# A change to a kernel

A Trainium2 kernel in raw Bass. Each change is traced through the code before it is run; then its result is given, and at the end why.

## The inputs

From the reference program:

~~~python
D_MODEL = 1024
BATCH = 1
SEQ = 256
DEPTH = 2
DEC_BATCH = 8
DEC_SEQ = 8
PAST_LEN = 2048
PAGE_SIZE = 128
MIX_WIDTH = D_MODEL
A_WIDTH = MIX_WIDTH // 2
B_WIDTH = MIX_WIDTH - A_WIDTH
CHUNK_A = 128
A_HEADS = 4
A_HEAD_DIM = A_WIDTH // A_HEADS
B_EXPAND = 128
B_HEADS = B_WIDTH // B_EXPAND
B_DK = B_EXPAND
B_DV = B_WIDTH // B_HEADS
B_QK = B_HEADS * B_DK
CHUNK_B = 64
IN_COLS = 2 * A_WIDTH + 2 * B_QK + 2 * B_WIDTH
SPLITS = [A_WIDTH, 2 * A_WIDTH, 2 * A_WIDTH + B_QK, 2 * A_WIDTH + 2 * B_QK, 2 * A_WIDTH + 2 * B_QK + B_WIDTH]
D_FF = 2816
N_EXPERTS = 8
TOP_K = 2
N_DENSE = (DEPTH + 1) // 2
N_MOE = DEPTH // 2
ALPHA = (2.0 * DEPTH) ** 0.25
BETA = (8.0 * DEPTH) ** -0.25
LN_EPS = 1e-5
RMS_EPS = 1e-6
kernel_name = "hymba_gmlp_hgrn2_deepnorm_adaln_moe_step"
_drawn_inputs = setup_inputs
def setup_inputs(seed: int = 0) -> dict:
    key = jax.random.key(seed)
    ks = jax.random.split(key, 32)
    def nrm(k, shape, scale):
        return jax.random.normal(k, shape, jnp.float32) * scale
    d = D_MODEL
    gate_offset = jnp.concatenate([jnp.zeros((2 * d,), jnp.float32), jnp.ones((d,), jnp.float32),
                                   jnp.zeros((2 * d,), jnp.float32), jnp.ones((d,), jnp.float32)])
    return {
        'x_prompt': nrm(ks[0], (BATCH, SEQ, d), 1.0),
        'x_sample': nrm(ks[1], (DEC_BATCH, DEC_SEQ, d), 1.0),
        'state_hgrn': nrm(ks[2], (DEPTH, DEC_BATCH, B_HEADS, B_DK, B_DV), 0.5),
        'c_prompt': nrm(ks[3], (BATCH, d), 1.0),
        'c_sample': nrm(ks[4], (DEC_BATCH, d), 1.0),
        'w_ada': nrm(ks[5], (DEPTH, d, 6 * d), 0.2 * d ** -0.5),
        'b_ada': nrm(ks[6], (DEPTH, 6 * d), 0.02) + gate_offset,
        'w_in': nrm(ks[7], (DEPTH, d, IN_COLS), d ** -0.5),
        'w_out': nrm(ks[8], (DEPTH, MIX_WIDTH, d), BETA * MIX_WIDTH ** -0.5),
        'a_ln_w': 1.0 + nrm(ks[9], (DEPTH, A_WIDTH), 0.02),
        'a_ln_b': nrm(ks[10], (DEPTH, A_WIDTH), 0.02),
        'a_ws': nrm(ks[11], (DEPTH, A_HEADS, CHUNK_A, CHUNK_A), CHUNK_A ** -0.5),
        'a_bs': 1.0 + nrm(ks[12], (DEPTH, A_HEADS, CHUNK_A), 0.02),
        'lb_logits': nrm(ks[13], (DEPTH, B_QK), 0.5),
        'b_norm_w': 1.0 + nrm(ks[14], (DEPTH, B_DV), 0.02),
        'ln1_w': 1.0 + nrm(ks[15], (DEPTH, d), 0.02),
        'ln1_b': nrm(ks[16], (DEPTH, d), 0.02),
        'ln2_w': 1.0 + nrm(ks[17], (DEPTH, d), 0.02),
        'ln2_b': nrm(ks[18], (DEPTH, d), 0.02),
        'w_ff_gate': nrm(ks[19], (N_DENSE, d, D_FF), d ** -0.5),
        'w_ff_up': nrm(ks[20], (N_DENSE, d, D_FF), d ** -0.5),
        'w_ff_down': nrm(ks[21], (N_DENSE, D_FF, d), BETA * D_FF ** -0.5),
        'w_router': nrm(ks[22], (N_MOE, d, N_EXPERTS), d ** -0.5),
        'e_gate': nrm(ks[23], (N_MOE, N_EXPERTS, d, D_FF), d ** -0.5),
        'e_up': nrm(ks[24], (N_MOE, N_EXPERTS, d, D_FF), d ** -0.5),
        'e_down': nrm(ks[25], (N_MOE, N_EXPERTS, D_FF, d), BETA * D_FF ** -0.5),
    }
def setup_inputs(seed=0):
    import zlib
    import numpy as np
    out = dict(_drawn_inputs(seed))
    spreads = {}
    factors = {'a_ln_w': 8.018, 'a_ln_b': 8.204, 'a_bs': 4.836, 'b_norm_w': 6.038}
    for name, (base, spread) in spreads.items():
        noise = np.random.default_rng([zlib.crc32(name.encode()), seed]).standard_normal(out[name].shape)
        drawn = base * np.exp(spread * noise) if base else spread * noise
        out[name] = __import__('jax').numpy.asarray(drawn.astype(out[name].dtype))
    for name, factor in factors.items():
        out[name] = (out[name] * factor).astype(out[name].dtype)
    return out
~~~

## The kernel

This version passes the check below. Parts that the changes do not touch are left out, as marked.

~~~python
from contextlib import ExitStack
import concourse.bass as bass
from concourse import mybir
ALU = mybir.AluOpType
ACT = mybir.ActivationFunctionType
AX = mybir.AxisListType
F32 = mybir.dt.float32
F32R = mybir.dt.float32r
I32 = mybir.dt.int32
P = 128
class Signal:
    def __init__(self, sem, per=1, base=0):
        self.sem, self.per, self.base = sem, per, base
    def at(self, turn, i=0):
        return turn * self.per + (self.base + i + 1)
def hybrid_trunk(nc, x_prompt, x_sample, state_hgrn, c_prompt, c_sample, w_ada, b_ada, w_in, w_out,
# ... lines 17 to 19 left out
    D = x_prompt.shape[2]
    TP = x_prompt.shape[1]
    NB, DS = x_sample.shape[0], x_sample.shape[1]
    TS = NB * DS
    T = TP + TS
    DEPTH = w_ada.shape[0]
    KD = D // P
# ... lines 27 to 33 left out
    NC = 1 + NB
# ... lines 35 to 40 left out
    CW = 256
    SLOT = KD * CW
    NFC = DFF // CW
    LEVELS = [64, 32, 16, 8, 4, 2, 1]
    NL = len(LEVELS) + 1
    DIAG, FINAL = 0, NL - 1
    assert TP == 2 * P and D == NFC * 0 + KD * P and DEPTH == 2 and DFF % CW == 0 and DS == 8
    WIN_ORDER = [6, 7, 4, 5, 8, 9, 2, 3, 0, 1, 10, 11]
    ADA_A = 2 * KD * P // CW
    NADA = 6 * D // CW
    NWIN = len(WIN_ORDER)
    NWO = D // CW
    RAW, SPL = 4, 3
# ... lines 54 to 61 left out
    for e in range(NE):
        for b in range(NEB):
            MOE_ORDER += [(e, "gate", b, i) for i in range(parts[b])]
# ... lines 65 to 75 left out
    split_keys = [("win", 0, c) for c in WIN_ORDER] + [("wout", 0, c) for c in range(NWO)]
    split_keys += [(k, 0, c) for k, c in FFN_ORDER]
    split_keys += [("win", 1, c) for c in WIN_ORDER] + [("wout", 1, c) for c in range(NWO)]
    split_index = {key: i for i, key in enumerate(split_keys)}
    NSPLIT = len(split_keys)
    NALL = DEPTH * NADA
# ... lines 82 to 98 stand in the diff
    for w in range(NWIN - 2):
        n = sum(c for (v, _), c in GROUPS.items() if v == w + 2)
# ... lines 101 to 112 stand in the diff
    for key in order:
        if key[1] < (NWIN if key[0] == "w" else NEARLY):
            s = key[1] % 2 if key[0] == "w" else 2 + key[1] % 4
        else:
            s, ring = ring % RAW, ring + 1
# ... lines 118 to 121 left out
    RAW_USES = times[:RAW]
    MOE_RAW0 = ring
    assert NR % SPL == 0 and NR % RAW == 0 and all(w % CW == 0 for _, w in EB)
    with ExitStack() as ctx:
        def sb(name, shape, dt=F32, c=ctx):
            return c.enter_context(nc.sbuf_tensor(name, shape, dt))
        def signal(name, per=1, base=0):
            return Signal(ctx.enter_context(nc.semaphore(name)), per, base)
        raw = sb("raw_ring", [P, RAW, SLOT])
# ... lines 131 to 133 left out
        ident = sb("ident", [P, P])
        ones = sb("ones", [P, P])
# ... lines 136 to 151 left out
        nmean = wide[:, 0:T]
# ... lines 153 to 213 left out
            before = sb("before", [P, P], c=c2)
# ... lines 215 to 237 left out
        banks = ctx.enter_context(nc.psum_tensor("bank", [P, 8, 512], F32))
        bank = [banks[:, i, :] for i in range(8)]
# ... lines 240 to 249 left out
        raw_in = [signal(f"raw_in{i}") for i in range(RAW + 2)]
        hi_ready = signal("hi_ready")
        lo_ready = signal("lo_ready")
# ... lines 253 to 259 stand in the diff
        act_link = signal("act_link")
# ... lines 261 to 275 left out
        D_ready = signal("D_ready", NL)
        E_ready = signal("E_ready", NL)
# ... lines 278 to 322 left out
        stat_act = signal("stat_act", 2 * 5)
# ... lines 324 to 336 left out
        rt_mm = signal("rt_mm")
# ... lines 338 to 378 left out
        TQ = T // 4
        LN_SUM = 1.0 / (32.0 * D)
        QUARTER_SUMS, MEAN_SUMS, ROOT_ROWS = range(3)
        SUMS_COPIED, MEAN_SQUARED, ROOTED, MEAN_COPIED, ROOT_COPIED = range(5)
# ... lines 383 to 407 left out
            return tiled((e_gate if kind == "gate" else e_up)[0, e])[:, k0:k0 + nk, c0:c0 + w]
# ... lines 409 to 418 left out
        def _(sp):
# ... lines 420 to 427 left out
            sp.dma_start(crow[1:NC, :], c_sample).then_inc(crow_in.sem, 16)
# ... lines 429 to 440 left out
            def expert_load(i, before_it):
                e, kind, b, part = MOE_ORDER[i]
                s = moe_raw(i)
                if before_it is None:
                    sp.wait_ge(ada_used.sem, NALL - RAW + i + 1)
                else:
                    sp.wait_ge(lo_ready.sem, before_it)
# ... lines 448 to 457 left out
            for n, (half, t) in enumerate((half, t) for half in range(2) for t in range(NT)):
                t0, nt = TILES[t]
                cols = slice(D // 2 * half, D // 2 * (half + 1))
                if n < RAW:
                    sp.wait_ge(raw_in[n].sem, rounds * (16 * NR // RAW) + 16 * (RAW_USES[n] + 1))
# ... lines 463 to 467 left out
        def _(pool):
# ... lines 469 to 509 left out
            for l in range(DEPTH):
# ... lines 511 to 528 left out
                if l == 0:
                    pool.wait_ge(ada_used.sem, NEARLY)
# ... lines 531 to 534 left out
                pool.wait_ge(lvl_done.sem, lvl_done.at(l, NL - 1))
# ... lines 536 to 573 left out
        def chunk_end(key):
            kind, l, c = key
            if kind == "win":
                w = WIN_ORDER.index(c)
                tiles = sum(NT if WIN_ORDER[v] // 2 in (1, 4) else 2 for v in range(w + 1))
# ... lines 579 to 581 left out
            if kind == "gate":
                return g_mm.sem, g_mm.at(c, 1)
            if kind == "up":
                return u_mm.sem, u_mm.at(c, 1)
            return d_mm.sem, d_mm.at(c, KD - 1)
# ... lines 587 to 595 stand in the diff
            return (0, 7, 3, 4)[f] if p == 0 else 0
        def score_rows(i, t):
# ... lines 598 to 609 left out
        def _(pe):
# ... lines 611 to 619 left out
            def ada(i, turn=True):
                w = slot_as(loaded(pe, ("ada", i)), "ada")
# ... lines 622 to 628 stand in the diff
                b = bank[ada_bank(p)]
                for kk in range(KD // 2):
                    for g in range(4):
                        last = pe.matmul(b[32 * g:32 * g + 32, 0:P], cT[:, KD // 2 * half + kk, :], w[:, kk, g * P:(g + 1) * P],
                                         start=(half == 0 and kk == 0), stop=(half == 1 and kk == KD // 2 - 1))
                last.then_inc(ada_used.sem, 1)
                if turn and half == 1 and p - adas[0] == 1:
                    ada_turn()
# ... lines 637 to 643 stand in the diff
                    ada(i)
            def split_chunk(key):
                i = split_index[key]
# ... lines 647 to 652 left out
            def win_first(l):
                parts_ = [(split_chunk(("win", l, WIN_ORDER[w])), w, m) for w in range(2) for m in range(2)]
                for kk in range(KD):
                    if kk % 2 == 0:
                        pe.wait_ge(h_lo.sem, h_lo.at(l, kk // 2))
                    for (wh, wl), w, m in parts_:
                        cols = slice(m * P, (m + 1) * P)
                        last = split_mm(bank[1 + 2 * w + m][:, 0:T], act_hi[:, kk, :], act_lo[:, kk, :],
                                        wh[:, kk, cols], wl[:, kk, cols], kk == 0, kk == KD - 1)
# ... lines 662 to 668 stand in the diff
            def win(l, w):
                wh, wl = split_chunk(("win", l, WIN_ORDER[w]))
                tok = WIN_ORDER[w] // 2 in (1, 4)
                for m in range(NT if tok else 2):
# ... lines 673 to 676 left out
                    for kk in range(KD):
                        if tok and m == 2:
                            if kk:
                                pe.matmul(b[0:TS, 0:CW], act_hi[:, kk, TP:T], wl[:, kk, :], start=False, stop=False)
                            last = pe.matmul(b[:, 0:CW], stack_r[:, kk, :], wh[:, kk, :], start=(kk == 0), stop=(kk == KD - 1))
                            if kk == 0:
                                pe.matmul(b[0:TS, 0:CW], act_hi[:, kk, TP:T], wl[:, kk, :], start=False, stop=False)
                        elif tok:
                            t0, n = TILES[m]
                            last = split_mm(b[0:n, 0:CW], act_hi[:, kk, t0:t0 + n], act_lo[:, kk, t0:t0 + n],
# ... lines 687 to 712 left out
            def shift(l, i):
                pe.wait_ge(z_ready.sem, z_ready.at(l, KD * i))
                pe.matmul(sum_banks(i)[0][:, 0:T], ones[:], xT[:, 0, :], start=True, stop=True).then_inc(sh_mm.sem, 1)
            def pair_sums(l, i, m):
                a = sum_banks(i)[0]
                if m == 0:
                    pe.wait_ge(sh_ready.sem, sh_ready.at(l, i))
                pe.wait_ge(dev_ready.sem, dev_ready.at(l, KD * i + m + 1))
                pe.wait_ge(sq_ready.sem, sq_ready.at(l, KD * i + m + 1))
                first, end = m == 0, m == KD - 2
                for j in range(2):
                    pe.matmul(a[32 * j:32 * j + 32, 0:T], ones[:, 0:32], xT[:, m + j, :], start=first, stop=end)
                for j in range(2):
                    last = pe.matmul(a[64 + 32 * j:96 + 32 * j, 0:T], ones[:, 0:32], lnx[:, j, :], start=first, stop=end)
                    last.then_inc(sq_used.sem, 1)
            def statistics(l, i):
                a, b = sum_banks(i)
                pe.wait_ge(stat_act.sem, stat_act.at(l, 5 * i + SUMS_COPIED))
                for c, rs in ((a, slice(0, 64)), (b, slice(64, 128))):
                    for j in range(4):
                        last = pe.matmul(c[32 * j:32 * j + 32, 0:TQ], ones[rs, 0:32], lnx[rs, 0, TQ * j:TQ * (j + 1)],
                                         start=True, stop=True)
                last.then_inc(stat_mm.sem, 1)
                pe.matmul(bank[3][:, 0:T], ones[0:64, :], lnx[0:64, 0, :], start=True, stop=True).then_inc(stat_mm.sem, 1)
            def spread_root(l, i):
                pe.wait_ge(stat_act.sem, stat_act.at(l, 5 * i + MEAN_COPIED))
# ... lines 739 to 747 stand in the diff
                    pe.wait_ge(x_in.sem, 16 * 2)
                if n >= 2:
                    pe.wait_ge(first_read.sem, n)
                for kk in range(4):
                    f0 = (4 * (n % 2) + kk) * P
                    last = pe.transpose(bank[1 + n % 2][:, kk * nt:(kk + 1) * nt], xtok[0:nt, t, f0:f0 + P],
                                        ident[0:nt, 0:nt])
# ... lines 755 to 757 left out
            for kk in range(KD):
                last = pe.transpose(bank[3][:, kk * NC:(kk + 1) * NC], crow[:, kk * P:(kk + 1) * P], ident[0:NC, 0:NC])
            last.then_inc(first_T.sem, 1)
            pe.wait_ge(first_read.sem, 1)
            for i in range(ADA_A):
                ada(i)
# ... lines 764 to 766 left out
                if i == 5:
                    pe.wait_ge(rows_in.sem, 16 * NROWS)
                    for l in range(DEPTH):
                        last = pe.transpose(bank[4][:, l * NV:(l + 1) * NV], vrow[:, l, :], ident[0:NV, 0:NV])
                    last.then_inc(first_T.sem, 1)
            ada_turn()
            for l in range(DEPTH):
                for w in range(NWIN):
                    if w == 0:
                        win_first(l)
                    elif w > 1:
                        win(l, w)
# ... lines 779 to 785 stand in the diff
                    if w == 4:
# ... lines 787 to 795 left out
                def mixing(t):
                    n = VTILES[t][2]
                    pe.wait_ge(vn_ready.sem, vn_ready.at(l, t))
# ... lines 799 to 805 stand in the diff
                    for h in range(H):
# ... lines 807 to 809 left out
                def turn_keys(t):
                    _, t0, n = VTILES[t]
                    pe.wait_ge(kd_scaled.sem, kd_scaled.at(l))
                    pe.wait_ge(P_read.sem, P_read.at(l, NL - 1))
                    for h in range(H):
                        last = pe.transpose(bank[3 + t][0:n, h * P:(h + 1) * P], k[:, h, t0:t0 + n], ident[:])
# ... lines 816 to 898 left out
                for j in range(2, KD):
# ... lines 900 to 902 left out
                    if j % 2:
                        pair_sums(l, 0, j - 3)
# ... lines 905 to 915 stand in the diff
                    for kk in range(KD):
                        if kk % 2 == 0:
                            pe.wait_ge(h_lo.sem, h_lo.at(0, 4 + kk // 2))
                        for n, ((wh, wl), b, done) in enumerate(first):
                            cols = slice(n % 2 * P, (n % 2 + 1) * P)
                            last = split_mm(bank[b][:, 0:T], act_hi[:, kk, :], act_lo[:, kk, :], wh[:, kk, cols], wl[:, kk, cols],
# ... lines 922 to 928 stand in the diff
                        if kind == "down":
                            pe.wait_ge(a_lo.sem, a_lo.at(c))
                            for m in range(KD):
# ... lines 932 to 934 left out
                                elif i >= 3:
# ... lines 936 to 943 left out
                                if c == NFC - 1 and m == 6:
                                    pair_sums(l, 1, 0)
                            continue
                        done, read, b0 = (g_mm, g_read, 1) if kind == "gate" else (u_mm, a_ready, 3)
                        for m in range(2):
                            pe.wait_ge(read.sem, read.at(c - 1, m))
                            for kk in range(KD):
                                last = split_mm(bank[b0 + m][:, 0:T], act_hi[:, kk, :], act_lo[:, kk, :],
# ... lines 952 to 963 stand in the diff
                if i >= 4:
                    pe.wait_ge(h2_lo.sem, i - 3)
                for kk in range(4):
                    for r0, r1, t0 in rows_of[t]:
                        last = pe.matmul(bank[1 + i % 4][r0:r1, kk * P:(kk + 1) * P], hf[:, 4 * half + kk, t0:t0 + r1 - r0],
                                         ident[:], start=True, stop=True)
                last.then_inc(h2_T.sem, 1)
            for a in range(4):
                pe.wait_ge(hp_ready.sem, hp_ready.at(DEPTH - 1, 4 + a))
# ... lines 973 to 982 stand in the diff
            pe.wait_ge(rt_row.sem, 1)
            for t in range(NT):
                for r0, r1, t0 in rows_of[t]:
                    last = pe.matmul(bank[5][r0:r1, 384 + t * NE:384 + (t + 1) * NE], lgT[:, t0:t0 + r1 - r0], ident[0:NE, 0:NE],
                                     start=True, stop=True)
            last.then_inc(rt_T.sem, 1)
            def places():
                pe.wait_ge(sel_ready.sem, 1)
                pe.wait_ge(consts.sem, 3 + DEPTH)
                for t, t0, n in VTILES:
                    for u in range(t):
                        pe.matmul(bank[6][:, t * NE:(t + 1) * NE], ones[:], sel[:, u, :], start=(u == 0), stop=False)
# ... lines 995 to 997 left out
                for t, t0, n in VTILES:
                    last = pe.matmul(bank[6][:, NT * NE:(NT + 1) * NE], ones[0:n, :], sel[0:n, t, :],
# ... lines 1000 to 1048 left out
            def turn(rd, e, b):
# ... lines 1050 to 1175 left out
        def _(act):
# ... lines 1177 to 1182 left out
            def make_hi(upto):
                while done[0] <= min(upto, NSPLIT - 1):
# ... lines 1185 to 1188 left out
                    act.activation(w_hi[:, i % SPL, :], slot, ACT.Copy).then_inc(hi_ready.sem, 1)
                    done[0] += 1
            def ada_rows(i):
                p, half = divmod(i, 2)
                if half == 0:
                    return
                act.wait_ge(ada_used.sem, i + 1)
                if p:
                    act.wait_ge(ada_T.sem, p)
                act.activation(ada_wide, bank[ada_bank(p)][:, 0:P], ACT.Copy).then_inc(ada_row.sem, 1)
            def squares(l, i, m):
                if m == 0:
                    act.wait_ge(sh_mm.sem, sh_mm.at(l, i))
                    act.activation(lnx[:, 2, :], sum_banks(i)[0][:, 0:T], ACT.Copy, scale=1.0 / P).then_inc(sh_ready.sem, 1)
# ... lines 1203 to 1205 left out
                    act.wait_ge(sq_used.sem, sq_used.at(l, KD * i + m - 2))
# ... lines 1207 to 1212 stand in the diff
                act.activation(lnx[:, 2, 0:TQ], a[:, 0:TQ], ACT.Square, scale=LN_SUM).then_inc(stat_act.sem, 1)
                act.wait_ge(stat_dve.sem, stat_dve.at(l, 2 * i + VARIANCE))
# ... lines 1215 to 1222 stand in the diff
                act.activation(tok_hi[:, t, 512 * half:512 * half + 512], bank[1 + i % 4][:, :], ACT.Copy).then_inc(h2_hi.sem, 1)
            def modulated(l, i, out):
                sh, sc = 3 * KD * i, 3 * KD * i + KD
                for a in range(4):
                    if (l, i) == (0, 0):
                        act.wait_ge(mod_read.sem, mod_read.at(0, 0))
# ... lines 1229 to 1239 left out
                    if (l, i) != (DEPTH - 1, 1):
                        ks = slice(2 * a, 2 * a + 2)
                        act.wait_ge(hp_ready.sem, hp_ready.at(l, 4 * i + a))
                        act.wait_ge(hs_ready.sem, hs_ready.at(l, 4 * i + a))
# ... lines 1244 to 1251 stand in the diff
                    act.wait_ge(raw_in[s].sem, rd * (16 * NR // RAW) + 16 * (RAW_USES[s] + i // RAW + 1))
                    if i >= SPL:
                        act.wait_ge(w_used.sem, w_used.at(rd, i - SPL))
                    act.activation(w_hi[:, (NSPLIT + i) % SPL, :], raw[:, s, :], ACT.Copy).then_inc(hi_ready.sem, 1)
            act.wait_ge(crow_in.sem, 16 * 2)
            act.activation(crow[:], crow[:], ACT.Silu).then_inc(crow_silu.sem, 1)
            for i in range(6):
                ada_rows(i)
            act.wait_ge(vec_ready.sem, 1)
            act.activation(lt[:, 2:4, :], lt[:, 0:2, :], ACT.Exp).then_inc(lt_exp.sem, 1)
            ada_rows(6)
            ada_rows(7)
            make_hi(0)
            evs = [0]
            for l in range(DEPTH):
                modulated(l, 0, hmix)
# ... lines 1268 to 1275 stand in the diff
                    what, half = WIN_ORDER[w] // 2, WIN_ORDER[w] % 2
                    for i in [j for kk in range(KD) for j in group_ada.get((0, kk), [])] if (l, w) == (0, 0) else []:
                        ada_rows(i)
# ... lines 1279 to 1281 left out
                    if w == NWIN - 1:
                        act.wait_ge(D_ready.sem, D_ready.at(l, FINAL))
                        act.activation(D_[:], D_[:], ACT.Exp).then_inc(E_ready.sem, 1)
                    for m in range(NT if what in (1, 4) else 2):
# ... lines 1286 to 1288 left out
                        if what in (1, 4):
                            t0, n = TILES[m]
                            dst = (vtok if what == 1 else itok)[0:n, m, half * CW:(half + 1) * CW]
                            src, func = b[0:n, 0:CW], ACT.Gelu if what == 1 and m < 2 else ACT.Copy
# ... lines 1293 to 1309 left out
                    if w == 2:
                        act.wait_ge(ws_T.sem, ws_T.at(l, 0))
                        act.activation(wsT[:].rearrange("p h t -> p (h t)"), bank[7][:, :], ACT.Copy).then_inc(ws_read.sem, 1)
                    if w == 1:
                        act.wait_ge(h_lo.sem, h_lo.at(l, 3))
                        act.activation(stack_r[:, :, 0:TS], act_hi[:, :, TP:T], ACT.Copy)
                        act.activation(stack_r[:, :, TS:2 * TS], act_lo[:, :, TP:T], ACT.Copy).then_inc(h_hi.sem, 1)
# ... lines 1317 to 1327 left out
                    if w == 8:
                        act.wait_ge(bias_in.sem, 16 * (l + 1))
                        act.activation(bsr[:], ws[0:2], ACT.Copy, scale=-1.0).then_inc(bias_hi.sem, 1)
# ... lines 1331 to 1333 left out
                for t, t0, n in VTILES:
                    act.wait_ge(kd_T.sem, kd_T.at(l, t))
                    act.activation(kd[0:n, t, :], bank[3 + t][0:n, :], ACT.Copy).then_inc(kd_ready.sem, 1)
                act.wait_ge(sp_mm.sem, sp_mm.at(l, 0))
                act.activation(kdsp[:, NT * AW:SLOT], bank[6][:, :], ACT.Copy).then_inc(sp_ready.sem, 1)
                act.wait_ge(mx_read.sem, mx_read.at(l, 2))
                act.activation(act_hi[:, 0:H, :], ug[:, 0:H, :], ACT.Copy).then_inc(mix_hi.sem, 1)
# ... lines 1341 to 1350 left out
                def mixed(t):
                    _, t0, n = VTILES[t]
                    act.wait_ge(ob_ready.sem, ob_ready.at(l, t))
                    act.activation(act_hi[:, H:2 * H, t0:t0 + n], ug[:, H:2 * H, t0:t0 + n], ACT.Copy).then_inc(mix_hi.sem, 1)
# ... lines 1355 to 1379 left out
                deviation(l, 0)
# ... lines 1381 to 1388 stand in the diff
                        for m in range(2):
# ... lines 1390 to 1397 left out
                        act.activation(dT_hi[c % 2].rearrange("p j t -> p (j t)"), aa[:, :], ACT.Copy).then_inc(a_hi.sem, 1)
# ... lines 1399 to 1404 left out
            act.wait_ge(rt_mm.sem, 1)
            act.activation(lgT[:], bank[5][0:NE, 0:T], ACT.Copy).then_inc(rt_row.sem, 1)
# ... lines 1407 to 1418 left out
            act.activation(spread[0:TS, 2, P - TS:P], ident[0:TS, 0:TS], ACT.Copy).then_inc(spread_ready.sem, 1)
            def gathered(rd, p, f):
                act.wait_ge(gx_mm.sem, gx_mm.at(rd, NF * p + f))
                act.activation(xg_hi[p % 2][:, 2 * f:2 * f + 2, :].rearrange("p k s -> p (k s)"),
                               bank[gather_bank(p, f)][:, :], ACT.Copy).then_inc(xg_hi_ready.sem, 1)
# ... lines 1424 to 1433 left out
            def turned(rd, e, b):
# ... lines 1435 to 1439 left out
                act.activation(aT_hi[:].rearrange("p j s -> p (j s)")[:, 0:w], bank[7][:, 0:w], ACT.Copy).then_inc(ea_hi.sem, 1)
# ... lines 1441 to 1449 left out
            def experts(rd):
# ... lines 1451 to 1454 left out
                for e in range(NE):
# ... lines 1456 to 1468 left out
                    for b in range(1, NEB):
# ... lines 1470 to 1482 left out
                        if b == 2:
# ... lines 1484 to 1488 left out
                            act.activation(GT[:, TP:T], bank[0][:, 2 * MW + P - TS:2 * MW + P], ACT.Copy).then_inc(GT_read.sem, 1)
# ... lines 1490 to 1506 left out
            for n in POOL_OUT:
# ... lines 1508 to 1511 left out
                act.activation(xtok[0:nt, t, cols], xtok[0:nt, t, cols], ACT.Copy, scale=fmv[0:nt, t, 3:4]).then_inc(f_by_rs.sem, 1)
        @block.vector
        def _(dve):
# ... lines 1515 to 1547 left out
            def deviation(l, i):
                dve.wait_ge(dev_ready.sem, dev_ready.at(l, KD * i + KD - 1))
                dve.wait_ge(stat_act.sem, stat_act.at(l, 5 * i + MEAN_SQUARED))
# ... lines 1551 to 1553 left out
                dve.wait_ge(stat_act.sem, stat_act.at(l, 5 * i + ROOTED))
                dve.reciprocal(nmean[:, 0:TQ], nmean[:, 0:TQ]).then_inc(stat_dve.sem, 1)
                dve.wait_ge(stat_act.sem, stat_act.at(l, 5 * i + MEAN_COPIED))
                for a in range(2):
                    minus_mean(l, i, a)
                dve.wait_ge(stat_act.sem, stat_act.at(l, 5 * i + ROOT_COPIED))
            def normalise(l, i, a):
# ... lines 1561 to 1563 left out
                dve.tensor_tensor(xT[:, ks, :], xT[:, ks, :], quarter(nmean[:], a), ALU.mult).then_inc(xn_ready.sem, 1)
                dve.wait_ge(xn_ready.sem, xn_ready.at(l, 4 * i + a))
            def modulate(l, i, out):
# ... lines 1567 to 1597 left out
                                             lnA[:, src, w0 + KD + kk:w0 + KD + kk + 1], ALU.mult, ALU.add)
                last.then_inc(x_ready.sem, 1)
# ... lines 1600 to 1606 stand in the diff
                    return
                sc = 4 * KD if part else KD
                ins = dve.tensor_scalar(modT[:, sc:sc + KD, :], modT[:, sc:sc + KD, :], 1.0, None, ALU.add)
                if (l, part) != (0, 0):
                    link(ins)
                    src, w0 = (l, V_LN1W) if part else (l - 1, V_LN2W)
                    w, b = (vecT[:, src, w0 + KD * j:w0 + KD * (j + 1)].unsqueeze(2).to_broadcast([P, KD, NC]) for j in range(2))
# ... lines 1614 to 1617 left out
                ins.then_inc(mod_read.sem, 1)
                dve.wait_ge(mod_read.sem, mod_read.at(l, part))
            def add_gated(m, b, gt, ready, read):
                dve.scalar_tensor_tensor(xT[:, m, 0:TP], b[:, 0:TP], modT[:, gt + m, 0:1], xT[:, m, 0:TP], ALU.mult, ALU.add)
                tmp = nmean[:, m % 2 * TS:(m % 2 + 1) * TS]
                dve.tensor_tensor(tmp.rearrange("p (b s) -> p b s", s=DS), b[:, TP:T].rearrange("p (b s) -> p b s", s=DS),
# ... lines 1624 to 1650 stand in the diff
            link(dve.tensor_tensor(lt[:, 4, :], l0, l1, ALU.max))
            link(dve.tensor_tensor(lt[:, 0, :], l0, lt[:, 4, :], ALU.subtract))
# ... lines 1653 to 1662 left out
            link(dve.tensor_tensor(lbv[:, 0, 0, :], lt[:, 2, :], lt[:, 2, :], ALU.subtract))
# ... lines 1664 to 1671 stand in the diff
                def take(i):
# ... lines 1673 to 1676 left out
                    for t, t0, n in VTILES[:3 if small else 2]:
                        mask = (ident[0:n, 0:n] if i == DIAG else lvl_mask[0:n, i - 1, 0:n]).bitcast(I32)
# ... lines 1679 to 1681 left out
                for w in range(NWIN):
                    make_lo(min(base + w + 2, base + NWIN - 1))
# ... lines 1684 to 1691 stand in the diff
                        for h in range(H):
# ... lines 1693 to 1705 left out
                    if w == NWIN - 1:
                        dve.wait_ge(E_ready.sem, E_ready.at(l, FINAL))
                        dve.tensor_tensor(k[:], k[:], D_[:], ALU.mult).then_inc(kd_scaled.sem, 1)
                    if 5 <= w < 9:
                        dve.wait_ge(proj_read.sem, proj_read.at(l, 10 + NT * (w - 5)))
                        c = WIN_ORDER[w - 1]
                        rows = (vtok if c // 2 == 1 else itok)[0:TS, 2, c % 2 * CW:(c % 2 + 1) * CW]
                        dve.tensor_tensor(rows, rows, low_rows, ALU.add).then_inc(tok_sum.sem, 1)
                    if w == 5:
# ... lines 1715 to 1722 stand in the diff
                        i = w - 4
# ... lines 1724 to 1727 left out
                        b4, d4 = blocks(bc, n, hb), blocks(D_, n, hb)
# ... lines 1729 to 1736 stand in the diff
                            dve.wait_ge(lvl_done.sem, lvl_done.at(l, i))
# ... lines 1738 to 1742 left out
                    if w == NWIN - 2:
                        dve.wait_ge(Z_ready.sem, Z_ready.at(l, NL - 2))
# ... lines 1745 to 1877 left out
                if l == 0:
# ... lines 1879 to 1918 left out
                    make_lo(at[("gate", 1)])
                    for c in range(NFC - 1):
# ... lines 1921 to 1928 stand in the diff
                        if c < NFC - 2:
                            make_lo(at[("gate", c + 2)])
# ... lines 1931 to 1941 left out
            def tokens_low(i):
                half, t = H2[i]
                cols = slice(512 * half, 512 * half + 512)
                r0 = TS if t == 2 else 0
# ... lines 1946 to 1954 stand in the diff
            link(dve.tensor_copy(lg[:, 0], bank[5][:, 384:384 + NT * NE].rearrange("p (t e) -> p t e", e=NE)))
# ... lines 1956 to 2028 left out
            def scattered(rd, e, m):
                dve.wait_ge(sc_mm.sem, sc_mm.at(rd, KD * e + m))
                b = bank[scatter_bank(e, m)]
                if e == NE - 1:
                    gt = 5 * KD + m
                    dve.scalar_tensor_tensor(xT[:, m, 0:TP], b[:, 0:TP], modT[:, gt, 0:1], xT[:, m, 0:TP], ALU.mult, ALU.add)
                    dve.tensor_tensor(accT[:, m, TP:T].rearrange("p (b s) -> p b s", s=DS), b[:, TP:T].rearrange("p (b s) -> p b s", s=DS),
                                      modT[:, gt, 1:NC].unsqueeze(2).to_broadcast([P, NB, DS]), ALU.mult).then_inc(sc_read.sem, 1)
# ... lines 2037 to 2189 left out
~~~

## The check

Each version is built for the chip and then run in the instruction-level simulator with its race detector on. The run must end, and the outputs must be finite and agree with the reference within bounds. A version can fail by a data race, a semaphore race, a deadlock, NaN or inf, wrong values, a read of memory that it has not written, or a refusal by the build. The simulator fills memory that was never written with NaN and refuses most reads of bytes that still belong to an earlier tile.

## Change 1, to the kernel above

~~~diff
--- before.py
+++ after.py
@@ -82,17 +82,19 @@
     GROUPS = {(0, 3): 2, (1, 0): 2}
     for w in range(2, NWIN - 1):
         tok = WIN_ORDER[w] // 2 in (1, 4)
-        if w < 5:
+        if w < 3:
             GROUPS.update({(w, 0): 2, (w, 2): 2} if tok else {(w, 0): 2, (w, 1): 2})
         else:
             GROUPS.update({(w, 1): 2})
-    LATE = 4
-    NEARLY = NALL - 3 * LATE
+    LATE = (6, 6, RAW)
+    NEARLY = NALL - sum(LATE)
+    LATE_AT = [NEARLY, NEARLY + LATE[0], NEARLY + LATE[0] + LATE[1]]
     group_ada, n = {}, ADA_A
     for key, cnt_ in GROUPS.items():
         group_ada[key] = list(range(n, n + cnt_))
         n += cnt_
     assert n == NEARLY
+    MOD_AT = 1 + min(w for (w, m), g in group_ada.items() if NADA - 1 in g)
     order = [("ada", i) for i in range(8)] + [("w", 0), ("w", 1), ("ada", 8)]
     order += [("w", 2), ("ada", 9), ("w", 3), ("ada", 10), ("ada", 11)]
     a = ADA_A + 4
@@ -101,12 +103,11 @@
         order += [("ada", i) for i in range(a, a + n // 2)] + ([("w", w + 4)] if w + 4 < NWIN else [])
         order += [("ada", i) for i in range(a + n // 2, a + n)]
         a += n
-    late = {split_index["gate", 0, 1]: NEARLY, split_index["win", 1, WIN_ORDER[2]]: NEARLY + LATE}
+    late = {split_index["gate", 0, 1]: 0, split_index["win", 1, WIN_ORDER[2]]: 1}
     for i in range(NWIN, NSPLIT):
-        order += [("ada", late[i] + j) for j in range(LATE)] if i in late else []
+        order += [("ada", LATE_AT[late[i]] + j) for j in range(LATE[late[i]])] if i in late else []
         order += [("w", i)]
-    order += [("ada", i) for i in range(NEARLY + 2 * LATE, NALL)]
-    assert LATE == RAW
+    order += [("ada", i) for i in range(LATE_AT[2], NALL)]
     assert sorted(i for k, i in order if k == "ada") == list(range(NALL))
     assert sorted(i for k, i in order if k == "w") == list(range(NSPLIT))
     loads, landed, times, holds, ring = [], {}, [0] * (RAW + 2), [None] * (RAW + 2), 0
@@ -253,7 +254,6 @@
         ada_used = signal("ada_used")
         ada_row = signal("ada_row")
         ada_T = signal("ada_T")
-        ada_sum = signal("ada_sum")
         tok_sum = signal("tok_sum", 4)
         mod_read = signal("mod_read", 2)
         dve_link = signal("dve_link")
@@ -587,9 +587,11 @@
         FREE_7 = group_ada[5, 1][0] // 2
         def ada_bank(p):
             if p >= NEARLY // 2:
-                return (5, 6, 7)[p % 3]
+                return (5, 4, 6, 4, 6, 7, 5, 4)[p - NEARLY // 2]
             return (6, 5 if ADA_A // 2 <= p < FREE_7 else 7)[p % 2]
         ada_wide = wide[:, 2 * CW - P:2 * CW]
+        one_of_four = ident[:].rearrange("p (m c) -> p m c", m=4)[:, :, 0:NC]
+        MOD_BEFORE = {ADA_A // 2: (0, 0), NADA // 2: (0, 1), NEARLY // 2: (1, 0), LATE_AT[2] // 2: (1, 1)}
         def scatter_bank(e, m):
             return (5, 7, 3, 4, 6)[m % 5] if e == NE - 1 else 0
         def gather_bank(p, f):
@@ -622,7 +624,7 @@
                 p, half = divmod(i, 2)
                 before_it = [j for j in range(p) if ada_bank(j) == ada_bank(p)]
                 if half == 0 and before_it:
-                    pe.wait_ge(ada_sum.sem, before_it[-1] + 1)
+                    pe.wait_ge(ada_row.sem, before_it[-1] + 1)
                 if half == 0 and p == FREE_7 + 1 - FREE_7 % 2:
                     pe.wait_ge(ws_read.sem, ws_read.at(0, 1))
                     pe.wait_ge(P_read.sem, P_read.at(0, DIAG))
@@ -637,7 +639,11 @@
             def ada_turn():
                 p = adas[0]
                 pe.wait_ge(ada_row.sem, p + 1)
-                pe.transpose(bank[ada_bank(p)][:, P:2 * P], ada_wide, ident[:]).then_inc(ada_T.sem, 1)
+                if p in MOD_BEFORE:
+                    pe.wait_ge(mod_read.sem, mod_read.at(*MOD_BEFORE[p]))
+                c = p % (NADA // 2)
+                pe.matmul(bank[0][:, 4 * NC * c:4 * NC * (c + 1)], ada_wide, one_of_four,
+                          start=True, stop=True).then_inc(ada_T.sem, 1)
                 adas[0] += 1
             def ada_group(l, w, m):
                 for i in group_ada.get((w, m), []) if l == 0 else []:
@@ -662,7 +668,7 @@
                         if kk == KD - 1:
                             last.then_inc(proj.sem, 1)
                     ada_group(l, 0, kk)
-                    if l and kk in (5, 7):
+                    if l and kk == 5:
                         ada_turn()
                 ada_group(l, 1, 0)
                 n_proj[0] += 4
@@ -739,9 +745,26 @@
                 pe.wait_ge(stat_dve.sem, stat_dve.at(l, 2 * i + INVERSE))
                 for j in range(4):
                     js = slice(32 * j, 32 * j + 32)
-                    last = pe.matmul(bank[1 + j][:, 512 - TQ:512], ones[js, :], nmean[js, 0:TQ],
+                    last = pe.matmul(bank[j][:, 512 - TQ:512], ones[js, :], nmean[js, 0:TQ],
                                      start=True, stop=True)
                 last.then_inc(stat_mm.sem, 1)
+            def norm_end(l, i):
+                n0 = LATE_AT[2 * l + i]
+                for j in range(2):
+                    ada(n0 + j, turn=False)
+                for m in range(4 if i else KD - 2, KD, 2):
+                    pair_sums(l, i, m)
+                ada(n0 + 2, turn=False)
+                statistics(l, i)
+                ada_turn()
+                ada(n0 + 3, turn=False)
+                spread_root(l, i)
+                pe.wait_ge(stat_act.sem, stat_act.at(l, 5 * i + ROOT_COPIED))
+                if LATE[2 * l + i] > 4:
+                    ada(n0 + 4, turn=False)
+                ada_turn()
+                if LATE[2 * l + i] > 5:
+                    ada(n0 + 5, turn=False)
             def turn_x(n):
                 t, t0, nt = VTILES[n // 2]
                 if n == 0:
@@ -779,7 +802,7 @@
                     if w == 2:
                         pe.wait_ge(prep_in.sem, 16 * (3 * l + 1))
                         if l:
-                            pe.wait_ge(ada_sum.sem, (NALL - LATE) // 2)
+                            pe.wait_ge(ada_row.sem, LATE_AT[2] // 2)
                         for h in range(H):
                             last = pe.transpose(bank[7][:, h * P:(h + 1) * P], ws[:, h, :], ident[:])
                         last.then_inc(ws_T.sem, 1)
@@ -799,7 +822,7 @@
                     if t == 2:
                         pe.wait_ge(proj_read.sem, proj_read.at(l, NEV - 1))
                     if t == 1 and l == 0:
-                        pe.wait_ge(ada_sum.sem, NEARLY // 2)
+                        pe.wait_ge(ada_row.sem, NEARLY // 2)
                     b = bank[(6, 7, 1)[t]]
                     bias = bsr[:] if t < 2 else bsr[:, :, 0:DS].unsqueeze(2).to_broadcast([2, H, NB, DS])
                     pe.matmul(b[:, 0:H * n], ones[0:2, :].bitcast(F32R), bias, start=True, stop=False)
@@ -905,11 +928,7 @@
                     if j in (2, 4, 6):
                         pe.wait_ge(st_new.sem, st_new.at(l, j // 2 - 1))
                         new_states(j // 2, bank[3:5])
-                pair_sums(l, 0, KD - 2)
-                statistics(l, 0)
-                spread_root(l, 0)
-                for i in range(NEARLY, NEARLY + LATE) if l == 0 else range(NALL - LATE, NALL):
-                    ada(i, turn=False)
+                norm_end(l, 0)
                 if l == 0:
                     first = [(split_chunk((kind, 0, 0)), b0 + m, done) for kind, b0, done in (("gate", 1, g_mm), ("up", 3, u_mm))
                              for m in range(2)]
@@ -922,7 +941,7 @@
                                             kk == 0, kk == KD - 1)
                             if kk == KD - 1:
                                 last.then_inc(done.sem, 1)
-                        if kk in (5, 7):
+                        if kk == 5:
                             ada_turn()
                     for kind, c in FFN_ORDER[2:]:
                         wh, wl = split_chunk((kind, 0, c))
@@ -952,12 +971,8 @@
                                                 wh[:, kk, m * P:(m + 1) * P], wl[:, kk, m * P:(m + 1) * P],
                                                 kk == 0, kk == KD - 1)
                             last.then_inc(done.sem, 1)
-                    for m in range(2, KD, 2):
-                        pair_sums(l, 1, m)
-                    statistics(l, 1)
-                    spread_root(l, 1)
-                    for i in range(NEARLY + LATE, NEARLY + 2 * LATE):
-                        ada(i, turn=False)
+                    pair_sums(l, 1, 2)
+                    norm_end(l, 1)
             rows_of = [[(0, P, 0)], [(0, P, P)], [(0, TS, TP), (TS, P, TP)]]
             def turn_tokens(i):
                 half, t = H2[i]
@@ -973,10 +988,8 @@
                 pe.wait_ge(hs_ready.sem, hs_ready.at(DEPTH - 1, 4 + a))
                 for kk in (2 * a, 2 * a + 1):
                     last = pe.matmul(bank[5][0:NE, 0:T], w_rt[:, kk, :], hf[:, kk, :], start=(kk == 0), stop=(kk == KD - 1))
-                if a in (1, 3):
-                    if a == 3:
-                        last.then_inc(rt_mm.sem, 1)
-                    ada_turn()
+                if a == 3:
+                    last.then_inc(rt_mm.sem, 1)
                 if a == 2:
                     turn_tokens(0)
             turn_tokens(1)
@@ -1207,6 +1220,7 @@
                 act.activation(lnx[:, m % 2, :], xT[:, m, :], ACT.Square).then_inc(sq_ready.sem, 1)
             def deviation(l, i):
                 a = sum_banks(i)[0]
+                ada_rows(LATE_AT[2 * l + i] + 1)
                 act.wait_ge(sq_used.sem, sq_used.at(l, KD * i + KD - 1))
                 act.activation(lnx[:, 0, :], a[:, 0:T], ACT.Copy).then_inc(stat_act.sem, 1)
                 act.wait_ge(stat_mm.sem, stat_mm.at(l, 3 * i + QUARTER_SUMS))
@@ -1215,8 +1229,9 @@
                 act.activation(nmean[:, 0:TQ], nmean[:, 0:TQ], ACT.Sqrt, scale=32.0 * 32.0, bias=eps[:, 2:3]).then_inc(stat_act.sem, 1)
                 act.wait_ge(stat_mm.sem, stat_mm.at(l, 3 * i + MEAN_SUMS))
                 act.activation(lnx[:, 3, :], bank[3][:, 0:T], ACT.Copy, scale=LN_SUM).then_inc(stat_act.sem, 1)
+                ada_rows(LATE_AT[2 * l + i] + 3)
                 act.wait_ge(stat_mm.sem, stat_mm.at(l, 3 * i + ROOT_ROWS))
-                act.activation(nmean.rearrange("p (j t) -> p j t", j=4), banks[:, 1:5, 512 - TQ:512], ACT.Copy).then_inc(stat_act.sem, 1)
+                act.activation(nmean.rearrange("p (j t) -> p j t", j=4), banks[:, 0:4, 512 - TQ:512], ACT.Copy).then_inc(stat_act.sem, 1)
             def tokens_high(i):
                 half, t = H2[i]
                 act.wait_ge(h2_T.sem, i + 1)
@@ -1244,8 +1259,6 @@
                         act.activation(act_hi[:, ks, :], out[:, ks, :], ACT.Copy).then_inc(h_hi.sem, 1)
                         if (l, i, a) == (0, 0, 0):
                             make_hi(1)
-                    elif a in (1, 2):
-                        ada_rows(NALL - LATE + 2 * a - 1)
             def expert_hi(rd, first, upto):
                 for i in range(first, upto + 1):
                     s = moe_raw(i)
@@ -1268,8 +1281,7 @@
                 base = split_index[("win", l, WIN_ORDER[0])]
                 if l:
                     make_hi(base + 2)
-                    for i in range(NEARLY + LATE, NEARLY + 2 * LATE):
-                        ada_rows(i)
+                    ada_rows(LATE_AT[1] + 5)
                 for w in range(NWIN):
                     if w != 1:
                         make_hi(min(base + w + 2, base + NWIN - 1))
@@ -1381,8 +1393,7 @@
                 modulated(l, 1, hf)
                 if l == 0:
                     make_hi(split_index["gate", 0, 1])
-                    for i in range(NEARLY, NEARLY + LATE):
-                        ada_rows(i)
+                    ada_rows(LATE_AT[0] + 5)
                     at = {key: split_index[(key[0], 0, key[1])] for key in FFN_ORDER}
                     make_hi(at[("gate", 1)])
                     for c in range(NFC):
@@ -1600,7 +1611,7 @@
                 dve.wait_ge(x_ready.sem, x_ready.at(src, 1 - i))
             def modulation(l, part):
                 a, b = ((0, 2 * KD), (2 * KD, NM if l == 0 else 5 * KD), (5 * KD, NM))[part]
-                dve.wait_ge(ada_sum.sem, l * (NADA // 2) + b * P // (2 * CW))
+                dve.wait_ge(ada_T.sem, l * (NADA // 2) + b * P // (2 * CW))
                 bias = vecT[:, l, V_ADA + a:V_ADA + b].unsqueeze(2).to_broadcast([P, b - a, NC])
                 link(dve.tensor_tensor(modT[:, a:b, :], bank[0][:, a * NC:b * NC].rearrange("p (m c) -> p m c", c=NC), bias, ALU.add))
                 if part == 2:
@@ -1624,27 +1635,13 @@
                                   modT[:, gt + m, 1:NC].unsqueeze(2).to_broadcast([P, NB, DS]), ALU.mult).then_inc(*read)
                 dve.wait_ge(*ready)
                 return dve.tensor_tensor(xT[:, m, TP:T], xT[:, m, TP:T], tmp, ALU.add)
-            def ada_sums(p):
-                c = p % (NADA // 2)
-                dve.wait_ge(ada_T.sem, p + 1)
-                dve.tensor_copy(bank[0][:, 4 * NC * c:4 * NC * (c + 1)].rearrange("p (m c) -> p m c", c=NC),
-                                bank[ada_bank(p)][:, P:2 * P].rearrange("p (m c) -> p m c", m=4)[:, :, 0:NC]).then_inc(ada_sum.sem, 1)
-            def ada_turned(l, w):
-                groups = [(w, m) for m in range(KD)] if l == 0 else []
-                for p in [i // 2 - 1 for g in groups for i in group_ada.get(g, []) if i % 2 == 0 and i > ADA_A]:
-                    ada_sums(p)
-                if (l, w) == (0, NWIN - 1):
-                    ada_sums(NEARLY // 2 - 1)
             dve.wait_ge(first_T.sem, 1)
             dve.tensor_copy(cT[:, :, 0:NC], bank[3][:, 0:KD * NC].rearrange("p (k c) -> p k c", c=NC)).then_inc(first_read.sem, 1)
-            ada_sums(0)
             for i, (t, half) in enumerate((t, half) for t in range(NT) for half in range(2)):
                 t0, n = TILES[t]
                 dve.wait_ge(first_T.sem, i + 2)
                 dve.tensor_copy(xT[:, 4 * half:4 * half + 4, t0:t0 + n],
                                 bank[1 + i % 2][:, 0:4 * n].rearrange("p (k t) -> p k t", t=n)).then_inc(first_read.sem, 1)
-                if i == 1:
-                    ada_sums(1)
             dve.wait_ge(first_T.sem, 2 * NT + 2)
             link(dve.tensor_copy(vecT[:], bank[4][:, 0:DEPTH * NV].rearrange("p (l v) -> p l v", v=NV)))
             l0, l1 = vecT[:, 0, V_LB:V_LB + H], vecT[:, 1, V_LB:V_LB + H]
@@ -1664,8 +1661,6 @@
             link(dve.tensor_scalar(lbv[:, :, 1, :], lbv[:, :, 0, :], -1.0, 1.0, ALU.mult, ALU.add))
             for l in range(DEPTH):
                 if l == 0:
-                    ada_sums(2)
-                    ada_sums(3)
                     modulation(0, 0)
                 modulate(l, 0, hmix)
                 base = split_index[("win", l, WIN_ORDER[0])]
@@ -1684,8 +1679,6 @@
                     if w == 0 and l == 0:
                         link(dve.tensor_scalar(xT[:], xT[:], ALPHA, None, ALU.mult))
                     if w == 1 and l:
-                        for p in range((NEARLY + LATE) // 2, (NALL - LATE) // 2):
-                            ada_sums(p)
                         modulation(l, 1)
                     if w == 2:
                         dve.wait_ge(proj_read.sem, proj_read.at(l, 3))
@@ -1715,8 +1708,6 @@
                         dve.wait_ge(ws_T.sem, ws_T.at(l, 1))
                         dve.tensor_tensor(wsS[:], bank[7][0:TS, 0:H * TS].rearrange("p (h t) -> p h t", h=H),
                                           same_seq[:].unsqueeze(1).to_broadcast([TS, H, TS]), ALU.mult).then_inc(ws_read.sem, 1)
-                    if not 4 <= w < NL + 3:
-                        ada_turned(l, w)
                     def blocks(ap, n, hb):
                         return ap[:, :, 0:n].rearrange("p h (b j) -> p h b j", j=2 * hb)
                     if w >= 4 and w - 4 < NL - 1:
@@ -1729,8 +1720,7 @@
                         mid = b4[:, :, :, hb - 1:hb].to_broadcast([P, H, n // (2 * hb), hb])
                         dve.tensor_tensor(d4[:, :, :, 0:hb], mid, b4[:, :, :, 0:hb], ALU.subtract)
                         dve.tensor_tensor(d4[:, :, :, hb:2 * hb], b4[:, :, :, hb:2 * hb], mid, ALU.subtract).then_inc(D_ready.sem, 1)
-                        ada_turned(l, w)
-                        if l == 0 and w == 5:
+                        if l == 0 and w == MOD_AT:
                             modulation(0, 1)
                         dve.wait_ge(E_ready.sem, E_ready.at(l, i))
                         if i:
@@ -1921,8 +1911,6 @@
                         if c:
                             gather_down(c - 1)
                         product(c)
-                        for p in range(NEARLY // 2, (NEARLY + LATE) // 2) if c == 0 else []:
-                            ada_sums(p)
                         make_lo(at[("up", c + 1)])
                         low_part(c)
                         make_lo(at[("down", c)])
@@ -1946,9 +1934,7 @@
                 dve.wait_ge(h2_hi.sem, i + 1)
                 dve.tensor_tensor((tok_hi if t == 2 else tok_lo)[r0:P, t, cols], bank[1 + i % 4][r0:P, :],
                                   tok_hi[r0:P, t, cols].bitcast(F32), ALU.subtract).then_inc(h2_lo.sem, 1)
-            ada_sums(NALL // 2 - 2)
             tokens_low(0)
-            ada_sums(NALL // 2 - 1)
             modulation(DEPTH - 1, 2)
             tokens_low(1)
             dve.wait_ge(rt_T.sem, 1)
~~~

### Trace

1. Hunks in order.
   - GROUPS, `LATE = (6, 6, RAW)`, `LATE_AT`, `MOD_AT` and the load order are redefined.
   - `ada_sum` is removed.
   - `ada_bank` gets a late table, and `one_of_four` and `MOD_BEFORE` are new.
   - `ada` waits on `ada_row`, and `ada_turn` becomes a matmul into bank 0.
   - `win_first` drops one turn.
   - `spread_root` moves to banks 0..3, and `norm_end` is new.
   - Bank 7 and mixing waits move to `ada_row`.
   - FFN and router turns are dropped or moved.
   - ACT `deviation` takes two `ada_rows`, reads banks 0:4, and later `ada_rows` calls move.
   - DVE loses `ada_sums`, and `modulation` waits on `ada_T`.

2. Counts. ADA_A = 8, NADA = 24, NALL = 48. GROUPS give 2+2, w=2 gives 4, and w=3..10 give 16, so 24 in all. NEARLY = 48-16 = 32 = 8+24, so the assert holds. LATE_AT = [32, 38, 44]. Chunk 23 lies in group (6,1), so MOD_AT = 7. Late w loads gain 16 instead of 12 companions; the ring offset at the end, `MOE_RAW0`, changes by 4, the same modulo RAW.

3. Turn count. Pairs 0..15 are early. The initial loop and the `ada_turn()` after it turn 0..3; groups turn one pair behind, so after chunk 31 the last turned is 14. The turn of 15 sits in an omitted line, as the last early turn (17) did before. Then `norm_end(0,0)` turns 16 and 17, `first` at kk=5 turns 18, `norm_end(0,1)` turns 19 and 20, `win_first(1)` turns 21, and `norm_end(1,0)` turns 22 and 23. That makes 24, matching `modulation(1,2)`: 12 + 48*128/512 = 24.

4. The new matmul. Output column (m,c) is the sum over partitions of `ada_wide[q,x]*ident[q,32m+c]`, that is `ada_wide[32m+c, x]`: the value the old transpose and copy delivered. Chunk c writes columns 36c..36c+35, at most 431. Both operands were a legal pair for the fp32 transpose. Could rows 9..31 of a group carry NaN, which 0*NaN would spread? They are products with `cT` columns past NC, and the old `ada` already read those columns; who fills them is left out. Quiet as far as the printed lines go.

5. Bank 0 collisions. The Trainium skill's PSUM page makes any PE write beside a VectorE read of the same bank and quadrant an error, even at other columns. DVE reads bank 0 in `modulation`.
   - (0,0) waits `ada_T` >= 4, and turn 4 waits `mod_read` 1.
   - (0,1) waits 12, and turn 12 waits 2.
   - (1,0) waits 16, and turn 16 waits 3.
   - (1,1) waits 22, and turn 22 waits 4.
   - (1,2) waits 24, with no later turn.
   
   Spread_root also writes bank 0, columns 432..511. It follows turn 16, 19 or 22, so the earlier modulation is over and the next needs a later turn. ACT reads bank 0 for ROOT_COPIED; the next `ada_turn` comes after `pe.wait_ge(stat_act.sem, ... ROOT_COPIED)`. Every bank 0 matmul here has start and stop, so no open group loses its bits.

6. Cycle at turn 12? DVE runs modulation(0,1) at w=7, waiting for turn 11, issued by PE after chunk 25 in group (7,1). D_ready for i=3 and that round's low rows precede it in DVE order, so the PE's w=7 projection is not seen to need later DVE work. The old call at w=5 waited on group (5,1), the same shape.

7. Cycle at turn 16? PE in `norm_end(0,0)` waits `mod_read` 3 from modulation(1,0). That call is in lines left out. If it stood behind DVE `deviation(0,0)`, PE would stop before `spread_root` and everything would hang. The printed lines do not place it; its need, 16 early pairs, is already met by the end of the win loop. This stays open.

8. Handshake in `norm_end(0,0)`.
   - PE issues 32, 33, pair_sums 6, 34 and statistics. ACT `ada_rows(33)` needs `ada_used` 34 and `ada_T` 16, then copies the sums.
   - Turn 16 needs `ada_row` 17, given.
   - Chunk 35 follows; ACT `ada_rows(35)` after MEAN_COPIED needs `ada_T` 17 and `ada_used` 36, both given.
   - ROOT_ROWS comes from spread_root, which needs MEAN_COPIED and INVERSE, neither behind `ada_rows(35)` in a circle.
   - Turn 17 needs `ada_row` 18.
   - Row 37 comes after modulated and make_hi(gate 1); turn 18 at kk=5 waits for it, and ACT needs no PE work past kk=5, since gate 1 reuses the split slot of the last wout chunk.

   The layer-1 case with four chunks stops after turn 23 without a leftover.

9. Ring slots. Six loads enter a ring of four: gate 0, up 0, 32, 33, then 34 takes gate 0's slot, 35 up 0's, 36 takes 32's. So chunk 34, now ahead of statistics, needs gate 0 already split. Chunk 40 needs win(1, w0) split likewise. `make_hi(gate 1)` and `make_hi(base + 2)` are the next calls after the norms, with three split slots, which fits earlier lookahead; the earlier calls are left out. Chunk 46 needs a wout slot, long split.

10. Late banks. Pair 17 uses bank 4 before statistics; state products used bank[3:5]. The old code wrote bank 3 in `statistics` after SUMS_COPIED; here, as there, pair_sums 6 waits the last dev_ready and sq_ready first. A DVE reader is ordered as well as it was for bank 3. Pair 19 in bank 4 follows the last down, which waited `a_lo` after the up banks were read. Pair 20 in bank 6 comes after the last dev_ready. Pair 16 in bank 5 before pair_sums 6 depends on the wout and sum banks, left out. Pair 23's bank 4 is read before turn 23, hence before turn_tokens.

11. Reuse waits. Mixing t=1 into bank 7 waits `ada_row` 16, which covers pair 15; ws of layer 1 into bank 7 waits 22, covering pair 21. FREE_7 = 10 makes pair 11 (chunk 22, group (6,1)) the first bank 7 user with the `ws_read` wait; before, it was chunk 26 in the same group. `ada_wide` (384..511) is clear of `nmean` (0..319). ACT `deviation` indexes LATE_AT up to 2 for the three norms; (1,1) would be index 3, but PE's `norm_end` is never called for it.

12. Weighing. No printed line breaks an order, a count or a value. The riskiest access is the PE write to bank 0 beside DVE's reads, closed by `pe.wait_ge(mod_read.sem, mod_read.at(*MOD_BEFORE[p]))`. The residue is a hang if modulation(1,0) or the pre-norm splits sit late, then a bank race for pair 16. The forecast is a pass, with a deadlock as the main alternative.

Verdict before the run: it passes the check (chance of passing: 69 in 100).

### Result

The version passed the check.

## Why change 1 passed

A near version deadlocked:

~~~text
DeadlockException: Deadlock detected!
simulate(): machine quiescent with 14 timeline(s) still parked — deadlock:
  Core 0: DVE waits for PE, PE waits for DVE.
  The program has branches, so an instruction said to be still to come may never run.
  Core 0: DVE is stuck at I-15368 (TensorTensor, kernel.py:1615): ada_T (Sem120) is 11 and must be >= 12. PE I-2591 (Matmult, kernel.py:644) would add 1, but comes 91 instructions after I-2495, where PE is stuck; 12 more instructions would add to it.
  Core 0: PE is stuck at I-2495 (EventSemaphore, just 
~~~

From that version to this one:

~~~diff
--- before.py
+++ after.py
@@ -95,4 +95,5 @@
         n += cnt_
     assert n == NEARLY
+    MOD_AT = 1 + min(w for (w, m), g in group_ada.items() if NADA - 1 in g)
     order = [("ada", i) for i in range(8)] + [("w", 0), ("w", 1), ("ada", 8)]
     order += [("w", 2), ("ada", 9), ("w", 3), ("ada", 10), ("ada", 11)]
@@ -1720,5 +1721,5 @@
                         dve.tensor_tensor(d4[:, :, :, 0:hb], mid, b4[:, :, :, 0:hb], ALU.subtract)
                         dve.tensor_tensor(d4[:, :, :, hb:2 * hb], b4[:, :, :, hb:2 * hb], mid, ALU.subtract).then_inc(D_ready.sem, 1)
-                        if l == 0 and w == 5:
+                        if l == 0 and w == MOD_AT:
                             modulation(0, 1)
                         dve.wait_ge(E_ready.sem, E_ready.at(l, i))
~~~

The easiest place to break is `modulation(0, 1)`, which waits for `ada_T` 12. Part 1 ends at 12 turns (0*12 + 48*128/512).

Turns run one pair behind in the early groups, so turn 11 is issued after chunk 25. By the new GROUPS, w=6 holds chunks 22 and 23, and chunks 24 and 25 lie in (7, 1). `MOD_AT = 1 + min(w ...)` gives 7, the round in which PE issues that turn. DVE therefore finishes rounds 5 and 6 and gives round 7 its D product before it waits.

In the near version the call stood at w == 5, two rounds earlier: round 5's D product was given, but the rest of round 5, from its `E_ready` wait on, and all of round 6 stood behind the wait. Its message shows DVE parked on `ada_T`, which is 11 and must be 12. The missing increment is the matmul in `ada_turn`, 91 instructions past the point where PE is stuck waiting for DVE. That means turn 10, after chunk 23, was done and turn 11 was not. The message is cut off before it names PE's wait; likely it is for DVE work that stands behind the call in round 5.

In the passing kernel before the change, chunks 24 and 25 lay in (5, 1), so w == 5 was the matching round. The rule that decides the case comes from the code and the message: engines run their own streams in order and meet only at semaphores.

The trace in hindsight. Step 6 decides it, with the right numbers: chunk 25 in (7, 1), MOD_AT 7, and the old call fed from (5, 1). Its conclusion, "not seen to need later DVE work", is an absence of evidence, and the last step names the bank 0 write as the riskiest access instead.

The run settles in the simulator the open doubts of step 7 (where modulation(1, 0) stands), step 9 (earlier splits) and step 10 (pair 16 in bank 5). Steps 3, 7, 8, 9 and 10 rested partly on left-out lines: the turn of pair 15, the order of FFN_ORDER, the sum banks. Step 4's NaN doubt about the `cT` columns past NC also rested on them. Whether the bank 0 ordering holds on a chip is not run.

To carry over. When work groups are moved to later rounds on one engine, recompute for each consumer wait on another engine the round in which its last increment is issued, including any one-behind lag, and check that the waiting engine has first done what the producer needs to get there.
